# A change to a kernel

A Trainium2 kernel in raw Bass for eight cores. Each change is traced through the code before it is run; then its result is given, and at the end why.

## The inputs

From the reference program:

~~~python
D_MODEL = 2048
BATCH = 4
SEQ = 2048
DEPTH = 1
CHUNK = 64
D_CONV = D_MODEL // 2
CONV_K = 3
D_POOL = D_MODEL // 2
POOL_WINDOWS = (2, 4, 8, 16)
N_POOL_GROUPS = len(POOL_WINDOWS)
POOL_GROUP_W = D_POOL // N_POOL_GROUPS
POOL_GROUP_OUT = D_MODEL // N_POOL_GROUPS
D_FF = ((8 * D_MODEL // 3 + 255) // 256) * 256
D_IN = 3 * D_CONV + D_POOL + 2 * D_MODEL
EPS = 1e-6
kernel_name = "hybrid_shortconv_multipool_gated_block"
def setup_inputs(seed: int = 0) -> dict:
    key = jax.random.key(seed)
    ks = jax.random.split(key, 16)
    f32 = jnp.float32
    L = DEPTH
    nrm = lambda k, shape, fan_in: jax.random.normal(k, shape, f32) * (fan_in ** -0.5)
    return {
        "x": jax.random.normal(ks[0], (BATCH, SEQ, D_MODEL), f32),
        "norm1_g": 1.0 + 0.02 * jax.random.normal(ks[1], (L, D_MODEL), f32),
        "w_in": nrm(ks[2], (L, D_MODEL, D_IN), D_MODEL),
        "b_gate": 0.01 * jax.random.normal(ks[3], (L, 2 * D_MODEL), f32),
        "conv_w": nrm(ks[4], (L, CONV_K, D_CONV), CONV_K),
        "conv_b": 0.01 * jax.random.normal(ks[5], (L, D_CONV), f32),
        "w_a_out": nrm(ks[6], (L, D_CONV, D_MODEL), D_CONV),
        "w_pool": nrm(ks[7], (L, N_POOL_GROUPS, POOL_GROUP_W, POOL_GROUP_OUT), POOL_GROUP_W),
        "pool_scale": 1.0 + 0.02 * jax.random.normal(ks[8], (L, D_MODEL), f32),
        "w_o": nrm(ks[9], (L, D_MODEL, D_MODEL), D_MODEL),
        "norm2_g": 1.0 + 0.02 * jax.random.normal(ks[10], (L, D_MODEL), f32),
        "w_ffn_gate": nrm(ks[11], (L, D_MODEL, D_FF), D_MODEL),
        "w_ffn_up": nrm(ks[12], (L, D_MODEL, D_FF), D_MODEL),
        "w_ffn_down": nrm(ks[13], (L, D_FF, D_MODEL), D_FF),
        "final_g": 1.0 + 0.02 * jax.random.normal(ks[14], (D_MODEL,), f32),
    }
~~~

## The kernel

This version passes the check below. Parts that the changes do not touch are left out, as marked.

~~~python
from contextlib import ExitStack
from collections import deque
import numpy as np
import concourse.bass as bass
import concourse.mybir as mybir
from concourse.bass_utils import run_bass_kernel_spmd
F32 = mybir.dt.float32
BF16 = mybir.dt.bfloat16
I32 = mybir.dt.int32
AF = mybir.ActivationFunctionType
ALU = mybir.AluOpType
NCORES = 8
D = 2048
T = 1024
H = 16
TT = T + H
DI = 8192
NB = 16
NF = 44
EPS = 1e-6
POOL_W = (2, 4, 8, 16)
CHUNKS = (4, 8, 8, 8, 8, 8)
F0 = [sum(CHUNKS[:c]) for c in range(len(CHUNKS))]
NCH = len(CHUNKS)
KB = 256
NPL = 2
XH = NB * H
XT = NB * 512
def dn_groups(c):
    return 16 // CHUNKS[c]
# ... lines 31 to 44 left out
UNITS = unit_plan()
def job_plan():
    jobs = [(u, 4096) for u in UNITS[:16]]
    for j in range(16):
        jobs += [(("gate", j), 4096), (("mix", j), 1280)]
    return jobs + [(u, 4096) for u in UNITS[32:]]
JOBS = job_plan()
JOFF = {}
# ... lines 53 to 56 left out
WTOTAL = _o
def pack_weights(inputs):
# ... lines 59 to 66 left out
    def kv(a):
        return a.reshape(a.shape[0] // 128, 128, a.shape[1]).transpose(1, 0, 2).reshape(128, -1)
    def quad(m1, c1, m2, c2):
        a = m1[:, c1 * 128:(c1 + 1) * 128]
        b = m2[:, c2 * 128:(c2 + 1) * 128]
        return np.concatenate([kv(a[:1024]), kv(a[1024:]), kv(b[:1024]), kv(b[1024:])], axis=1)
# ... lines 73 to 109 left out
    def __init__(self, h):
        self.h = h
        self.count = 0
class Res:
    def __init__(self, name, psum=False):
        self.name = name
        self.psum = psum
        self.reset()
    def reset(self):
        self.w = []
        self.r = []
        self.pr = []
    def tokens(self):
        return self.w + self.r + self.pr
class Emitter:
    def __init__(self, nc):
        self.nc = nc
        self.sems = []
        self.res = []
        self.cur = None
        self.eng = None
        self.waited = {}
        self.engsem = {}
    def sem(self, h):
        s = Sem(h)
        self.sems.append(s)
        return s
    def resource(self, name, psum=False):
        r = Res(name, psum)
        self.res.append(r)
        return r
    def begin_pass(self, name, eng):
        self.cur = name
        self.eng = eng
        self.waited = {}
        for s in self.sems:
            s.count = 0
        for r in self.res:
            r.reset()
    def wait_tokens(self, engname, toks):
        if self.cur != engname:
            return
        need = {}
        for (s, v) in toks:
            if need.get(s, 0) < v:
                need[s] = v
        for s, v in need.items():
            if self.waited.get(s, 0) >= v:
                continue
            self.eng.wait_ge(s.h, v)
            self.waited[s] = v
    def hand(self, new, olds):
        if isinstance(new, (list, tuple)):
            for n in new:
                self.hand(n, olds)
            return
        toks = [t for o in olds for t in o.tokens()]
        best = {}
        for (s, v) in toks + new.pr:
            if best.get(s, 0) < v:
                best[s] = v
        new.pr = list(best.items())
    def op(self, engname, fn, reads=(), writes=(), sem=None, inc=1):
        toks = []
        own = self.engsem.get(engname)
        for r in reads:
            toks += r.w
            if r.psum:
                toks += [t for t in r.r if t[0] is not own]
        for w in writes:
            toks += w.w + w.r + w.pr
        self.wait_tokens(engname, toks)
        ins = fn(self.eng) if self.cur == engname else None
        s = sem if sem is not None else self.engsem[engname]
        s.count += inc
        if ins is not None:
            ins.then_inc(s.h, inc)
        tok = (s, s.count)
        for r in reads:
            r.r.append(tok)
        for w in writes:
            if w.r:
                w.pr = w.r
                w.r = []
                w.w = [tok]
            else:
                w.w.append(tok)
        return tok
def build_nc():
    nc = bass.Bass("TRN2", target_bir_lowering=False)
    def din(name, shape, dt=F32):
        return nc.dram_tensor(name, list(shape), dt, kind="ExternalInput").ap()
# ... lines 202 to 205 left out
    out_d = nc.dram_tensor("out", [128, 2 * XT], F32, kind="ExternalOutput").ap()
    out_v = out_d.rearrange("p (h b t) -> p h b t", h=2, b=NB)
    with ExitStack() as es:
        def sb(name, shape, dt):
            return es.enter_context(nc.sbuf_tensor(name, shape, dt))
        arena = sb("arena", [128, 204 * KB], F32)
        prm = sb("prm", [128, 128], F32)
        ones = sb("ones", [128, 128], F32)
        halo = sb("halo", [128, 256], BF16)
        rh = sb("rh", [128, 16], F32)
# ... lines 216 to 219 left out
        hc16 = sb("hc16", [128, 16], F32)
        ps = es.enter_context(nc.psum_tensor("ps", [128, 4096], F32))
        nsem = [0]
        def hsem():
            nsem[0] += 1
            return es.enter_context(nc.semaphore("sm%d" % nsem[0]))
        em = Emitter(nc)
        engh = {k: hsem() for k in ("act", "dve", "pe", "pool")}
        em.engsem = {k: em.sem(h) for k, h in engh.items()}
        def dsem():
            return em.sem(hsem())
        s_h, s_p, s_c = dsem(), dsem(), dsem()
        s_x = [dsem() for _ in range(8)]
        s_x1 = [dsem() for _ in range(16)]
        s_o = [dsem() for _ in range(NB)]
        s_slot = [dsem() for _ in range(3)]
        s_ex = [dsem() for _ in range(2)]
        block = es.enter_context(nc.Block())
        ab = arena[:, :].bitcast(BF16)
        def fa(kb, n, o=0):
            a = int(kb * KB) + o
            return arena[:, a:a + n]
        def ba(kb, n, o=0):
            a = int(kb * KB) * 2 + o
            return ab[:, a:a + n]
        def kt(ap):
            return ap.rearrange("p (k t) -> p k t", t=512)
        RAW = [156, 164, 172]
        PCS = [180 + 2 * i for i in range(6)]
        PCS1 = PCS + [112 + 2 * i for i in range(4)]
        TB = 192
        HB = {"11": 0, "12": 8, "21": 16, "22": 24, "s4": 32, "s1": 40, "s6": 48}
        MB = {"11": 64, "12": 72, "21": 80, "22": 88, "s4": 96, "s1": 104, "s6": 112}
        ALIAS = {"s3": "12", "s7": "21"}
        x1v = fa(0, 2 * XT).rearrange("p (h b t) -> p h b t", h=2, b=NB)
        xsv = fa(64, 2 * XT).rearrange("p (h b t) -> p h b t", h=2, b=NB)
        Hv = {k: kt(ba(b, 4096)) for k, b in HB.items()}
        Mv = {k: kt(ba(b, 4096)) for k, b in MB.items()}
        for k_, a_ in ALIAS.items():
            Hv[k_] = Hv[a_]
            Mv[k_] = Mv[a_]
        bu = ba(120, 8192).rearrange("p (k t) -> p k t", t=T)
        plv = [ba(136, 4096).rearrange("p (k t) -> p k t", t=T), ba(56, 4096).rearrange("p (k t) -> p k t", t=T)]
        R2 = [fa(64, 1040), fa(64, 1040, 1040)]
        R3 = [fa(64, 1024, 2080), fa(64, 1024, 3104)]
        V1 = [fa(64, 1040, 4128), fa(64, 1040, 5168)]
        P1 = fa(64, 1040, 6208)
        P2 = fa(64, 1040, 7248)
        gtB = [fa(144, 512), fa(146, 512)]
        exb = [ba(148, 1280), ba(148, 1280, 1280)]
        tS = [fa(TB + 6 * p, 512) for p in range(2)]
        tD = [fa(TB + 6 * p + 2, 512) for p in range(2)]
        tE = [fa(TB + 6 * p + 4, 512) for p in range(2)]
        sqr = [fa(128 + 2 * i, 512) for i in range(8)]
        xh = fa(144, 256)
        sqh = fa(145, 256)
        rT = [fa(148, 512), fa(150, 512)]
        warmz = ba(153, 512)
        xgv = ba(120, 8192).rearrange("p (b t) -> p b t", t=512)
        S2 = fa(152, 1024).rearrange("p (h t) -> p h t", h=2)
        SF = fa(120, 1024).rearrange("p (h t) -> p h t", h=2)
        hTh = halo[:, :].rearrange("p (k t) -> p k t", t=16)
        PW = lambda c: prm[:, c:c + 1]
        G1, G2, GF = 80, 96, 112
        def bank(b):
            return ps[:, b * 512:(b + 1) * 512]
        res = em.resource
        R = {nm: res(nm) for nm in ["prm", "ones", "pos", "cnt", "inv", "tmp16", "hc16", "halo", "xh", "sqh", "rh",
                                    "P1", "P2", "bu", "warm"]}
        r_pl = [res("pl%d" % i) for i in range(2)]
        r_bank = [res("bank%d" % i, True) for i in range(8)]
        r_xs = [res("xs%d" % i) for i in range(8)]
        r_sqr = [res("sqr%d" % i) for i in range(8)]
        r_rT = [res("rT%d" % i) for i in range(2)]
        r_H = {k: [res("H%s_%d" % (k, i)) for i in range(8)] for k in HB}
        r_M = {k: [res("M%s_%d" % (k, i)) for i in range(8)] for k in MB}
        r_N = {k: [res("N%s_%d" % (k, i)) for i in range(8)] for k in MB}
        for d_ in (r_H, r_M, r_N):
            for k_, a_ in ALIAS.items():
                d_[k_] = d_[a_]
        r_raw = [{q: res("raw%d_%s" % (i, q)) for q in ("11", "12", "21", "22")} for i in range(3)]
        r_pc = {o: res("pc%d" % o) for o in PCS1}
        r_ex = [res("ex%d" % i) for i in range(2)]
        r_tS = [res("tS%d" % i) for i in range(2)]
        r_tD = [res("tD%d" % i) for i in range(2)]
        r_tE = [res("tE%d" % i) for i in range(2)]
        r_R2 = [res("R2%d" % i) for i in range(2)]
        r_R3 = [res("R3%d" % i) for i in range(2)]
        r_V = [res("V%d" % i) for i in range(2)]
        r_gB = [res("gB%d" % i) for i in range(2)]
        r_x1 = [[res("x1_%d_%d" % (h, b)) for b in range(NB)] for h in range(2)]
        r_xg = [res("xg%d" % b) for b in range(NB)]
        r_S = [res("S%d" % h) for h in range(2)]
        r_SF = [res("SF%d" % h) for h in range(2)]
        r_out = [res("out%d" % b) for b in range(NB)]
        r_act = [{k: res("act%d%s" % (i, k)) for k in HB} for i in range(5)]
        for d_ in r_act:
            for k_, a_ in ALIAS.items():
                d_[k_] = d_[a_]
        AO = {"11": 0, "12": 1, "21": 2, "22": 3, "s4": 4, "s1": 5, "s6": 6, "s3": 1, "s7": 2}
        def actv(slot, op):
            return ba(120 + 7 * slot + AO[op], 512)
        def program():
            def act(fn, reads, writes):
                em.op("act", fn, reads, writes)
            def dve(fn, reads, writes):
                em.op("dve", fn, reads, writes)
            def tt(out, a, b, op, reads, writes, eng="dve"):
                em.op(eng, lambda e: e.tensor_tensor(out=out, in0=a, in1=b, op=op), reads, writes)
            def acopy(out, a, reads, writes):
                em.op("act", lambda e: e.copy(out=out, in_=a), reads, writes)
            def stt(out, a, s, b, op0, op1, reads, writes, eng="dve"):
                em.op(eng, lambda e: e.scalar_tensor_tensor(out=out, in0=a, scalar=s, in1=b, op0=op0, op1=op1), reads,
                      writes)
            def func(out, a, f, reads, writes, **kw):
                em.op("act", lambda e: e.activation(out=out, in_=a, func=f, **kw), reads, writes)
            def spdma(out, a, reads, writes, sem):
                em.op("sp", lambda e: e.dma_start(out=out, in_=a), reads, writes, sem=sem, inc=16)
            def mmg(out, lhs, rhs, n, start, reads, writes):
                def f(e):
                    ins = None
                    for k in range(n):
                        ins = e.matmul(out, lhs(k), rhs(k), start=(start and k == 0), stop=(k == n - 1),
                                       skip_group_check=True)
                    return ins
                em.op("pe", f, reads, writes)
            rawq = lambda n: r_raw[n % 3]
            def quadv(n):
                v = ba(RAW[n % 3], 4096).rearrange("p (q k c) -> p q k c", q=4, k=8)
                return {"11": v[:, 0], "12": v[:, 1], "21": v[:, 2], "22": v[:, 3]}
            issued = {"n": 0}
            def issue():
                n = issued["n"]
                if n >= len(UNITS):
                    return
                issued["n"] = n + 1
                off, sz = JOFF[UNITS[n]]
                em.op("pool", lambda e: e.dma_start(out=ba(RAW[n % 3], sz), in_=wpack[:, off:off + sz]),
                      writes=list(rawq(n).values()), sem=s_slot[n % 3], inc=16)
            def issue_mix(j):
                if j >= 16:
                    return
                off, sz = JOFF[("mix", j)]
                if j < 2:
                    em.hand(r_ex[j], r_rT + [R["warm"]])
                em.op("pool", lambda e: e.dma_start(out=exb[j % 2], in_=wpack[:, off:off + sz]), writes=[r_ex[j % 2]],
                      sem=s_ex[j % 2], inc=16)
            ring = {"list": PCS1, "n": 0}
            def take(n):
                p = [ring["list"][(ring["n"] + q) % len(ring["list"])] for q in range(n)]
                ring["n"] += n
                return p
            ASPEC = [("s5", "11", "12", ALU.add), ("s1", "11", "22", ALU.add), ("s2", "21", "22", ALU.add),
                     ("s7", "12", "22", ALU.subtract), ("s6", "21", "11", ALU.subtract)]
            BSPEC = [("s4", "21", "11", ALU.subtract), ("s1", "11", "22", ALU.add), ("s6", "11", "12", ALU.add),
                     ("s3", "12", "22", ALU.subtract), ("s7", "21", "22", ALU.add)]
            queue = deque()
            wsum = {}
            sqc = {"n": 0}
            def prep(n):
                if n >= len(UNITS) or UNITS[n][0] == "ff" and UNITS[n][1] == 0 and UNITS[n][2] < NPL:
                    return
                if n == 16:
                    ring["list"] = PCS
                    ring["n"] = 0
                q, rq = quadv(n), rawq(n)
                place = n >= 16
                pcs = take(3 if place else 5)
                ops = {"11": (q["11"], rq["11"]), "22": (q["22"], rq["22"])}
                for i, (name, a, c, op) in enumerate(ASPEC):
                    if place and i >= 3:
                        t = {"s7": "12", "s6": "21"}[name]
                        dst, rd = q[t], rq[t]
                    else:
                        dst, rd = ba(pcs[i], 1024).rearrange("p (k c) -> p k c", k=8), r_pc[pcs[i]]
                    ops[name] = (dst, rd)
                    queue.append(lambda dst=dst, rd=rd, a=a, c=c, op=op: tt(dst, q[a], q[c], op, [rq[a], rq[c]], [rd]))
                wsum[n] = ops
            def pump(n):
                for _ in range(min(n, len(queue))):
                    queue.popleft()()
            PSPEC = [(0, "s5", "22", True), (1, "22", "s4", True), (2, "s1", "s1", True), (0, "11", "s3", False),
                     (1, "s2", "11", False), (2, "s7", "s7", False), (0, "s6", "s6", False)]
            def products(n, k0, nk, banks, mv, mr):
                ops = wsum[n]
                out = []
                for (bi, wn, bn, st) in PSPEC:
                    w, rw = ops[wn]
                    def go(B=banks[bi], w=w, rw=rw, bn=bn, st=st):
                        mmg(bank(B), lambda k: w[:, k0 + k, :], lambda k: mv(bn, k), nk, st, [rw] + mr(bn), [r_bank[B]])
                    out.append(go)
                return out
            def run_group(prods, urg, carry, left=0, extra=None):
                for s in range(7):
                    prods[s]()
                    if extra and s in extra:
                        extra[s]()
                    for c in (carry if s == 0 else urg[s - 1]):
                        c()
                    pump(-(-len(queue) // (7 - s + 7 * left)))
                return urg[6]
            gctr = {"n": 0}
            def parity():
                p = gctr["n"] % 2
                gctr["n"] += 1
                return p, (3 * p, 3 * p + 1, 3 * p + 2)
            def common(par, bk):
                X, Y, Z = bk
                return {
                    0: [lambda: acopy(tS[par], bank(X), [r_bank[X]], [r_tS[par]])],
                    1: [lambda: tt(tD[par], bank(Y), tS[par], ALU.subtract, [r_bank[Y], r_tS[par]], [r_tD[par]])],
                    2: [lambda: tt(tS[par], bank(Z), tD[par], ALU.add, [r_bank[Z], r_tD[par]], [r_tS[par]])],
                    3: [],
                    4: [lambda: tt(tS[par], tS[par], bank(Y), ALU.subtract, [r_tS[par], r_bank[Y]], [r_tS[par]])],
                    5: [], 6: [],
                }
            def c11(par, Z, dst=None, rdst=None):
                dst, rdst = (tD[par], r_tD[par]) if dst is None else (dst, rdst)
                return lambda: tt(dst, bank(Z), tD[par], ALU.add, [r_bank[Z], r_tD[par]], [rdst])
            def c22(par, X, dst=None, rdst=None):
                dst, rdst = (tS[par], r_tS[par]) if dst is None else (dst, rdst)
                return lambda: tt(dst, bank(X), tS[par], ALU.add, [r_bank[X], r_tS[par]], [rdst])
            dve(lambda e: e.memset(warmz, 0.0), [], [R["warm"]])
            dve(lambda e: e.memset(ones[:, :], 1.0), [], [R["ones"]])
            def warm(n):
                def f(e):
                    ins = None
                    for _ in range(n):
                        ins = e.matmul(bank(7), warmz[:, 0:128], warmz, start=True, stop=True)
                    return ins
                em.op("pe", f, reads=[R["warm"]], writes=[r_bank[7]])
            spdma(xh, x_d[:, 0:XH], [], [R["xh"]], s_h)
            spdma(prm[:, :], prm_d[:, :], [], [R["prm"]], s_c)
            for q in range(8):
                h, b0 = divmod(q * 4, NB)
                spdma(xsv[:, h, b0:b0 + 4, :], x_d[:, XH + q * 2048:XH + (q + 1) * 2048], [], [r_xs[q]], s_x[q])
                if q == 3:
                    spdma(pos_sb[:, :], pos16[:, :], [], [R["pos"]], s_p)
            em.wait_tokens("pool", [t for r_ in r_xs[0:2] for t in r_.w])
            issue()
            em.wait_tokens("pool", [t for r_ in r_xs[0:4] for t in r_.w])
            issue()
            em.wait_tokens("pool", [t for r_ in r_xs[0:6] for t in r_.w])
            issue()
            warm(24)
            def ones_mm(out, rhs, start, stop, reads, writes):
                em.op("pe", lambda e: e.matmul(out, ones[:, :], rhs, start=start, stop=stop, skip_group_check=True),
                      [R["ones"]] + reads, writes)
            func(sqh, xh, AF.Square, [R["xh"]], [R["sqh"]])
            for b in range(NB):
                ones_mm(bank(6)[:, 0:16], sqh[:, b * 16:(b + 1) * 16], b == 0, b == NB - 1, [R["sqh"]], [r_bank[6]])
            def rstd(dst, src, rsrc, rdst):
                func(dst, src, AF.Sqrt, rsrc, rdst, scale=1.0 / D, bias=EPS)
                dve(lambda e: e.reciprocal(out=dst, in_=dst), rdst, rdst)
            def squares(h):
                for b in range(NB):
                    n = h * NB + b
                    func(sqr[n % 8], xsv[:, h, b, :], AF.Square, [r_xs[n // 4]], [r_sqr[n % 8]])
                    ones_mm(bank(4 + h), sqr[n % 8], b == 0, b == NB - 1, [r_sqr[n % 8]], [r_bank[4 + h]])
                    if b % 4 == 3 and h == 0:
                        warm(2)
            def scale1(h):
                for b in range(NB):
                    k, kk = ("1" if b < 8 else "2") + str(h + 1), b % 8
                    rx = r_xs[(h * NB + b) // 4]
                    if b % 4 == 3:
                        i = sqc["n"] % 2
                        sqc["n"] += 1
                        func(tE[i], xsv[:, h, b, :], AF.Copy, [rx, R["prm"]], [r_tE[i]], scale=PW(G1 + b))
                        tt(Hv[k][:, kk, :], tE[i], rT[h], ALU.mult, [r_tE[i], r_rT[h]], [r_H[k][kk]], "pool")
                        continue
                    stt(Hv[k][:, kk, :], xsv[:, h, b, :], PW(G1 + b), rT[h], ALU.mult, ALU.mult,
                        [rx, r_rT[h], R["prm"]], [r_H[k][kk]])
            squares(0)
            rstd(rh[:, :], bank(6)[:, 0:16], [r_bank[6]], [R["rh"]])
            for b in range(NB):
                stt(hTh[:, b, :], xh[:, b * 16:(b + 1) * 16], PW(G1 + b), rh[:, :], ALU.mult, ALU.mult,
                    [R["xh"], R["rh"], R["prm"]], [R["halo"]])
            rstd(rT[0], bank(4), [r_bank[4]], [r_rT[0]])
            scale1(0)
            def conv_tail(j, s):
                func(R3[s], R2[s][:, 16:1040], AF.Identity, [r_R2[s], R["prm"]], [r_R3[s]], scale=PW(48 + j),
                     bias=PW(56 + j))
                for sh, pc in ((2, 32 + j), (1, 40 + j)):
                    queue.appendleft(lambda sh=sh, pc=pc: stt(
                        R3[s], R2[s][:, 16 - sh:1040 - sh], PW(pc), R3[s], ALU.mult, ALU.add,
                        [r_R2[s], r_R3[s], R["prm"]], [r_R3[s]]))
            def halo_mm(n, B):
                q, rq = quadv(n), rawq(n)
                def f(e):
                    ins = None
                    for n_, (x0, x1_) in enumerate((("11", "12"), ("21", "22"))):
                        for k in range(16):
                            w = q[x0 if k < 8 else x1_]
                            ins = e.matmul(bank(B)[:, 16 * n_:16 * n_ + 16], w[:, k % 8, :], hTh[:, k, :],
                                           start=(k == 0), stop=(k == 15))
                    return ins
                em.op("pe", f, reads=list(rq.values()) + [R["halo"]], writes=[r_bank[B]])
            def halo_cv(B, s):
                acopy(hc16[:, :], bank(B)[:, 0:16], [r_bank[B]], [R["hc16"]])
                tt(R2[s][:, 0:16], bank(B)[:, 16:32], hc16[:, :], ALU.mult, [r_bank[B], R["hc16"]], [r_R2[s]])
            def std_mm(n, wsel, B, mv, rm):
                q, rq = quadv(n), rawq(n)
                for k in range(16):
                    kq = wsel + ("1" if k < 8 else "2")
                    em.op("pe", lambda e, k=k, kq=kq: e.matmul(bank(B), q[kq][:, k % 8, :], mv(k), start=(k == 0),
                                                               stop=(k == 15)), [rq[kq], rm(k)], [r_bank[B]])
            def hmv(h):
                return (lambda k: Hv[("1" if k < 8 else "2") + str(h + 1)][:, k % 8, :],
                        lambda k: r_H[("1" if k < 8 else "2") + str(h + 1)][k % 8])
            def std_ew(s, half, Bc, Bv, p):
                acopy(tE[p], bank(Bc), [r_bank[Bc]], [r_tE[p]])
                tt(R2[s][:, 16 + half * 512:528 + half * 512], bank(Bv), tE[p], ALU.mult, [r_bank[Bv], r_tE[p]],
                   [r_R2[s]])
            for r_ in r_R2 + r_R3:
                em.hand(r_, r_xs[0:4])
            for r_ in r_V + [R["P1"], R["P2"]] + [r_pc[o] for o in PCS1[6:]]:
                em.hand(r_, r_xs)
            halo_mm(0, 2)
            std_mm(0, "1", 0, *hmv(0))
            std_mm(0, "2", 1, *hmv(0))
            squares(1)
            rstd(rT[1], bank(5), [r_bank[5]], [r_rT[1]])
            halo_mm(1, 3)
            std_mm(1, "1", 6, *hmv(0))
            std_mm(1, "2", 7, *hmv(0))
            scale1(1)
            halo_cv(2, 0)
            std_ew(0, 0, 0, 1, 0)
            halo_cv(3, 1)
            std_ew(1, 0, 6, 7, 1)
            def hsum(spec):
                name, a, c, op = spec
                for k in range(0, 8, 4):
                    s = slice(k, k + 4)
                    tt(Hv[name][:, s, :], Hv[a][:, s, :], Hv[c][:, s, :], op, r_H[a][s] + r_H[c][s], r_H[name][s])
            std_mm(0, "1", 2, *hmv(1))
            std_mm(0, "2", 3, *hmv(1))
            std_mm(1, "1", 4, *hmv(1))
            std_mm(1, "2", 5, *hmv(1))
            hsum(BSPEC[0])
            prep(2)
            pump(2)
            std_ew(0, 1, 2, 3, 0)
            issue()
            hsum(BSPEC[1])
            conv_tail(0, 0)
            pump(2)
            pump(3)
            std_ew(1, 1, 4, 5, 1)
            issue()
            hsum(BSPEC[2])
            hsum(BSPEC[3])
            hsum(BSPEC[4])
            conv_tail(1, 1)
            em.hand(R["bu"], r_sqr[0:4])
            em.hand(r_pl[0], r_sqr[4:8])
            for r_ in r_gB:
                em.hand(r_, [R["xh"], R["sqh"]])
            for g, w in enumerate(POOL_W):
                dve(lambda e, g=g, w=w: e.tensor_scalar(out=cnt_sb[:, g * 16:(g + 1) * 16], in0=pos_sb[:, :],
                                                        scalar1=float(w), scalar2=None, op0=ALU.min),
                    [R["pos"]], [R["cnt"]])
            dve(lambda e: e.reciprocal(out=inv_sb[:, :], in_=cnt_sb[:, :]), [R["cnt"]], [R["inv"]])
            def pool_tail(j, s, g):
                bufs = [(P1, R["P1"]), (P2, R["P2"])]
                cur, rc = V1[s], r_V[s]
                sh = 1
                for step in range(g + 1):
                    dst, rd = bufs[step % 2]
                    lo = 2 * sh - 1
                    queue.append(lambda dst=dst, rd=rd, cur=cur, rc=rc, lo=lo, sh=sh: tt(
                        dst[:, lo:TT], cur[:, lo:TT], cur[:, lo - sh:TT - sh], ALU.add, [rc], [rd]))
                    cur, rc = dst, rd
                    sh *= 2
                w = POOL_W[g]
                dst, rd = plv[j // 4][:, j % 4, :], r_pl[j // 4]
                def fin(cur=cur, rc=rc):
                    stt(dst, cur[:, H:TT], 1.0 / w, V1[s][:, H:TT], ALU.mult, ALU.subtract, [rc, r_V[s]], [rd])
                    tt(tmp16[:, :], cur[:, H:H + 16], inv_sb[:, g * 16:(g + 1) * 16], ALU.mult, [rc, R["inv"]],
                       [R["tmp16"]])
                    tt(dst[:, 0:16], tmp16[:, :], V1[s][:, H:H + 16], ALU.subtract, [R["tmp16"], r_V[s]], [rd])
                queue.append(fin)
            hv = lambda bn, k: Hv[bn][:, k, :]
            hr = lambda bn: r_H[bn]
            carry = []
            for n in range(2, 16):
                kind, idx = UNITS[n]
                par, bk = parity()
                X, Y, Z = bk
                prods = products(n, 0, 8, bk, hv, hr)
                urg = common(par, bk)
                prep(n + 1)
                if kind == "cv":
                    s = idx % 2
                    halo_mm(n, 6 + s)
                    urg[0].append(lambda s=s: halo_cv(6 + s, s))
                    urg[3].append(lambda X=X, par=par: acopy(tE[par], bank(X), [r_bank[X]], [r_tE[par]]))
                    urg[5].append(c11(par, Z))
                    urg[6] += [c22(par, X),
                               lambda s=s, par=par, Y=Y: tt(R2[s][:, 16:528], bank(Y), tD[par], ALU.mult,
                                                            [r_bank[Y], r_tD[par]], [r_R2[s]]),
                               lambda s=s, par=par: tt(R2[s][:, 528:1040], tE[par], tS[par], ALU.mult,
                                                       [r_tE[par], r_tS[par]], [r_R2[s]]),
                               lambda s=s, idx=idx: conv_tail(idx, s)]
                elif kind == "b":
                    j0, j1 = 2 * idx, 2 * idx + 1
                    urg[3].append(lambda X=X, j0=j0: tt(bu[:, j0, 512:1024], bank(X), R3[0][:, 512:1024], ALU.mult,
                                                        [r_bank[X], r_R3[0]], [R["bu"]]))
                    urg[4].append(lambda Y=Y, j1=j1: tt(bu[:, j1, 0:512], bank(Y), R3[1][:, 0:512], ALU.mult,
                                                        [r_bank[Y], r_R3[1]], [R["bu"]]))
                    urg[5].append(c11(par, Z))
                    urg[5].append(lambda par=par, j0=j0: tt(bu[:, j0, 0:512], tD[par], R3[0][:, 0:512], ALU.mult,
                                                            [r_tD[par], r_R3[0]], [R["bu"]]))
                    urg[6].append(c22(par, X))
                    urg[6].append(lambda par=par, j1=j1: tt(bu[:, j1, 512:1024], tS[par], R3[1][:, 512:1024], ALU.mult,
                                                            [r_tS[par], r_R3[1]], [R["bu"]]))
                else:
                    halo_mm(n, 6)
                    for s in range(2):
                        urg[0].append(lambda s=s: acopy(V1[s][:, 0:16], bank(6)[:, 16 * s:16 * s + 16], [r_bank[6]],
                                                        [r_V[s]]))
                    urg[3].append(lambda X=X: acopy(V1[0][:, 528:1040], bank(X), [r_bank[X]], [r_V[0]]))
                    urg[4].append(lambda Y=Y: acopy(V1[1][:, 16:528], bank(Y), [r_bank[Y]], [r_V[1]]))
                    urg[5].append(c11(par, Z, V1[0][:, 16:528], r_V[0]))
                    urg[6].append(c22(par, X, V1[1][:, 528:1040], r_V[1]))
                    urg[6].append(lambda idx=idx: pool_tail(2 * idx, 0, idx))
                    urg[6].append(lambda idx=idx: pool_tail(2 * idx + 1, 1, idx))
                carry = run_group(prods, urg, carry)
                issue()
                if n == 13:
                    issue_mix(0)
                if n == 14:
                    issue_mix(1)
            handed = {"mg": False}
            mtmp = r_V + r_R2 + r_R3 + [R["P1"], R["P2"]] + [r_pc[o] for o in PCS1[6:]]
            def msum(spec, kk, v, rv):
                name, a, c, op = spec
                tt(v[name][:, kk, :], v[a][:, kk, :], v[c][:, kk, :], op, [rv[a][kk], rv[c][kk]], [rv[name][kk]])
            def mix_parts(j, par):
                wa = exb[j % 2][:, 0:1024].rearrange("p (k c) -> p k c", k=8)
                wp = exb[j % 2][:, 1024:1280].rearrange("p (k c) -> p k c", k=2)
                g = j // 4
                kh, kk = ("1", j) if j < 8 else ("2", j - 8)
                def ya(half):
                    def pe():
                        mmg(bank(6), lambda k: wa[:, k, :], lambda k: bu[:, k, half * 512:half * 512 + 512], 8, True,
                            [r_ex[j % 2], R["bu"]], [r_bank[6]])
                    sg, rs = (tD[par], r_tD[par]) if half == 0 else (tE[par], r_tE[par])
                    def ew():
                        tt(sg, bank(6), sg, ALU.mult, [r_bank[6], rs], [rs])
                    return pe, ew
                def yb(half):
                    def pe():
                        pv, rp = plv[g // 2], r_pl[g // 2]
                        mmg(bank(7), lambda k: wp[:, k, :],
                            lambda k: pv[:, 2 * (g % 2) + k, half * 512:half * 512 + 512], 2, True, [r_ex[j % 2], rp],
                            [r_bank[7]])
# ... lines 678 to 693 left out
            for n in range(16, 32):
                j = n - 16
                par, bk = parity()
                X, Y, Z = bk
# ... lines 698 to 738 left out
            em.hand(r_S, r_ex + r_gB)
            def addx(h, b, src, rsrc, eng="dve"):
                return lambda: tt(x1v[:, h, b, :], src, x1v[:, h, b, :], ALU.add, rsrc + [r_x1[h][b]], [r_x1[h][b]],
                                  eng)
            def residual(par, bk, j):
                X, Y, Z = bk
# ... lines 745 to 762 left out
            def to_xg(b):
                func(xgv[:, b, :], x1v[:, 0, b, :], AF.Copy, [r_x1[0][b], R["prm"]], [r_xg[b]], scale=PW(G2 + b))
# ... lines 765 to 767 left out
                    def go(h=h, b=b, i=i):
                        if xg and h == 0:
                            to_xg(b)
                        if last and i == 3:
                            return
                        square(h, b, S, rS, first and i in (0, 1), engs[i])
# ... lines 774 to 791 left out
            def stats(S, rS, eng_last):
                ones_mm(bank(6), S[:, 0, :], True, True, [rS[0]], [r_bank[6]])
                i = square(1, 15, S, rS, False, "pe")
                ones_mm(bank(7), S[:, 1, :], True, False, [rS[1]], [r_bank[7]])
                ones_mm(bank(7), tE[i], False, True, [r_tE[i]], [r_bank[7]])
                for h in range(2):
                    rstd(S[:, h, :], bank(6 + h), [r_bank[6 + h]], [rS[h]])
# ... lines 799 to 819 left out
            def plain1(f, Bg, Bu, p):
                tt(tD[p], bank(Bg), S2[:, 0, :], ALU.mult, [r_bank[Bg], r_S[0]], [r_tD[p]])
                func(tD[p], tD[p], AF.Silu, [r_tD[p]], [r_tD[p]])
                tt(tS[p], bank(Bu), S2[:, 0, :], ALU.mult, [r_bank[Bu], r_S[0]], [r_tS[p]])
                o = "11" if f % 2 == 0 else "21"
                tt(actv(slot_of(0), o), tS[p], tD[p], ALU.mult, [r_tS[p], r_tD[p]], [r_act[slot_of(0)][o]])
            def plain2(f, Bg, Bu, p):
                func(tS[p], bank(Bg), AF.Silu, [r_bank[Bg]], [r_tS[p]])
                o = "12" if f % 2 == 0 else "22"
                tt(actv(slot_of(0), o), bank(Bu), tS[p], ALU.mult, [r_bank[Bu], r_tS[p]], [r_act[slot_of(0)][o]])
            def nmv(h):
                return (lambda k: Mv[("1" if k < 8 else "2") + str(h + 1)][:, k % 8, :],
                        lambda k: r_N[("1" if k < 8 else "2") + str(h + 1)][k % 8])
            def nsum(spec):
                name, a, c, op = spec
                for k in range(0, 8, 4):
                    s = slice(k, k + 4)
                    tt(Mv[name][:, s, :], Mv[a][:, s, :], Mv[c][:, s, :], op, r_N[a][s] + r_N[c][s], r_N[name][s])
# ... lines 838 to 857 left out
            def act_sums(slot, odd):
                for i in ((0, 1, 3, 4) if odd else (2,)):
                    name, a, c, op = BSPEC[i]
                    ra = r_act[slot]
                    tt(actv(slot, name), actv(slot, a), actv(slot, c), op, [ra[a], ra[c]], [ra[name]])
# ... lines 863 to 869 left out
            for n in range(N0 + NPL, len(UNITS)):
# ... lines 871 to 873 left out
                if u[0] == "ff":
# ... lines 875 to 878 left out
                    X, Y, Z = bk
# ... lines 880 to 915 left out
            for b in range(NB):
# ... lines 917 to 923 left out
                spdma(out_v[:, :, b, :], x1v[:, :, b, :], rr, [r_out[b]], s_o[b])
            em.wait_tokens("sp", [t for r_ in r_out for t in r_.w])
        @block.sync
        def _(e):
            em.begin_pass("sp", e)
            program()
        @block.scalar
        def _(e):
            em.begin_pass("act", e)
            program()
        @block.vector
        def _(e):
            em.begin_pass("dve", e)
            program()
        @block.gpsimd
        def _(e):
            em.begin_pass("pool", e)
            program()
        @block.tensor
        def _(e):
            em.begin_pass("pe", e)
            program()
    return nc
def make_in_maps(inputs):
    f = lambda a: np.ascontiguousarray(np.asarray(a, dtype=np.float32))
    x = f(inputs["x"])
    B, S, _ = x.shape
# ... lines 951 to 963 left out
        xh = np.zeros((H, D), np.float32)
# ... lines 965 to 976 left out
def kernel(**inputs):
    in_maps, (B, S) = make_in_maps(inputs)
    nc = build_nc()
    res = run_bass_kernel_spmd(nc, in_maps, core_ids=list(range(NCORES)))
    out = np.stack([np.asarray(r["out"]).reshape(128, 2, NB, 512).transpose(1, 3, 2, 0).reshape(T, D)
                    for r in res.results], axis=0)
    return out.reshape(B, S, D).astype(np.float32)
~~~

## The check

Each version is built for the chip and then run in the instruction-level simulator with its race detector on. The run must end, and the outputs must be finite and agree with the reference within bounds. A version can fail by a data race, a semaphore race, a deadlock, NaN or inf, wrong values, a read of memory that it has not written, or a refusal by the build. The simulator fills memory that was never written with NaN and refuses most reads of bytes that still belong to an earlier tile.

## Change 1, to the kernel above

~~~diff
--- before.py
+++ after.py
@@ -252,7 +252,7 @@
         MB = {"11": 64, "12": 72, "21": 80, "22": 88, "s4": 96, "s1": 104, "s6": 112}
         ALIAS = {"s3": "12", "s7": "21"}
         x1v = fa(0, 2 * XT).rearrange("p (h b t) -> p h b t", h=2, b=NB)
-        xsv = fa(64, 2 * XT).rearrange("p (h b t) -> p h b t", h=2, b=NB)
+        xsv = fa(64.25, 2 * XT).rearrange("p (h b t) -> p h b t", h=2, b=NB)
         Hv = {k: kt(ba(b, 4096)) for k, b in HB.items()}
         Mv = {k: kt(ba(b, 4096)) for k, b in MB.items()}
         for k_, a_ in ALIAS.items():
@@ -262,6 +262,9 @@
         plv = [ba(136, 4096).rearrange("p (k t) -> p k t", t=T), ba(56, 4096).rearrange("p (k t) -> p k t", t=T)]
         R2 = [fa(64, 1040), fa(64, 1040, 1040)]
         R3 = [fa(64, 1024, 2080), fa(64, 1024, 3104)]
+        R2e = [fa(56, 1040), fa(56, 1040, 1040)]
+        R3e = [fa(128.25, 1024), fa(128.25, 1024, 1024)]
+        xsg = [ba(32, 8192).rearrange("p (b t) -> p b t", t=512), ba(136.5, 8192).rearrange("p (b t) -> p b t", t=512)]
         V1 = [fa(64, 1040, 4128), fa(64, 1040, 5168)]
         P1 = fa(64, 1040, 6208)
         P2 = fa(64, 1040, 7248)
@@ -270,11 +273,11 @@
         tS = [fa(TB + 6 * p, 512) for p in range(2)]
         tD = [fa(TB + 6 * p + 2, 512) for p in range(2)]
         tE = [fa(TB + 6 * p + 4, 512) for p in range(2)]
-        sqr = [fa(128 + 2 * i, 512) for i in range(8)]
-        xh = fa(144, 256)
-        sqh = fa(145, 256)
-        rT = [fa(148, 512), fa(150, 512)]
-        warmz = ba(153, 512)
+        sqr = [fa(180 + 2 * i, 512) for i in range(4)]
+        xh = fa(48, 256)
+        sqh = fa(49, 256)
+        warmz = ba(50, 512)
+        S1 = fa(52, 1024).rearrange("p (h t) -> p h t", h=2)
         xgv = ba(120, 8192).rearrange("p (b t) -> p b t", t=512)
         S2 = fa(152, 1024).rearrange("p (h t) -> p h t", h=2)
         SF = fa(120, 1024).rearrange("p (h t) -> p h t", h=2)
@@ -289,8 +292,11 @@
         r_pl = [res("pl%d" % i) for i in range(2)]
         r_bank = [res("bank%d" % i, True) for i in range(8)]
         r_xs = [res("xs%d" % i) for i in range(8)]
-        r_sqr = [res("sqr%d" % i) for i in range(8)]
-        r_rT = [res("rT%d" % i) for i in range(2)]
+        r_sqr = [res("sqr%d" % i) for i in range(4)]
+        r_S1 = [res("S1_%d" % i) for i in range(2)]
+        r_xsg = [[res("xsg%d_%d" % (h, b)) for b in range(NB)] for h in range(2)]
+        r_R2e = [res("R2e%d" % i) for i in range(2)]
+        r_R3e = [res("R3e%d" % i) for i in range(2)]
         r_H = {k: [res("H%s_%d" % (k, i)) for i in range(8)] for k in HB}
         r_M = {k: [res("M%s_%d" % (k, i)) for i in range(8)] for k in MB}
         r_N = {k: [res("N%s_%d" % (k, i)) for i in range(8)] for k in MB}
@@ -361,7 +367,7 @@
                     return
                 off, sz = JOFF[("mix", j)]
                 if j < 2:
-                    em.hand(r_ex[j], r_rT + [R["warm"]])
+                    em.hand(r_ex[j], r_xsg[1])
                 em.op("pool", lambda e: e.dma_start(out=exb[j % 2], in_=wpack[:, off:off + sz]), writes=[r_ex[j % 2]],
                       sem=s_ex[j % 2], inc=16)
             ring = {"list": PCS1, "n": 0}
@@ -455,55 +461,24 @@
                 spdma(xsv[:, h, b0:b0 + 4, :], x_d[:, XH + q * 2048:XH + (q + 1) * 2048], [], [r_xs[q]], s_x[q])
                 if q == 3:
                     spdma(pos_sb[:, :], pos16[:, :], [], [R["pos"]], s_p)
+            issue()
             em.wait_tokens("pool", [t for r_ in r_xs[0:2] for t in r_.w])
             issue()
             em.wait_tokens("pool", [t for r_ in r_xs[0:4] for t in r_.w])
-            issue()
-            em.wait_tokens("pool", [t for r_ in r_xs[0:6] for t in r_.w])
             issue()
             warm(24)
             def ones_mm(out, rhs, start, stop, reads, writes):
                 em.op("pe", lambda e: e.matmul(out, ones[:, :], rhs, start=start, stop=stop, skip_group_check=True),
                       [R["ones"]] + reads, writes)
-            func(sqh, xh, AF.Square, [R["xh"]], [R["sqh"]])
-            for b in range(NB):
-                ones_mm(bank(6)[:, 0:16], sqh[:, b * 16:(b + 1) * 16], b == 0, b == NB - 1, [R["sqh"]], [r_bank[6]])
             def rstd(dst, src, rsrc, rdst):
                 func(dst, src, AF.Sqrt, rsrc, rdst, scale=1.0 / D, bias=EPS)
                 dve(lambda e: e.reciprocal(out=dst, in_=dst), rdst, rdst)
-            def squares(h):
-                for b in range(NB):
-                    n = h * NB + b
-                    func(sqr[n % 8], xsv[:, h, b, :], AF.Square, [r_xs[n // 4]], [r_sqr[n % 8]])
-                    ones_mm(bank(4 + h), sqr[n % 8], b == 0, b == NB - 1, [r_sqr[n % 8]], [r_bank[4 + h]])
-                    if b % 4 == 3 and h == 0:
-                        warm(2)
-            def scale1(h):
-                for b in range(NB):
-                    k, kk = ("1" if b < 8 else "2") + str(h + 1), b % 8
-                    rx = r_xs[(h * NB + b) // 4]
-                    if b % 4 == 3:
-                        i = sqc["n"] % 2
-                        sqc["n"] += 1
-                        func(tE[i], xsv[:, h, b, :], AF.Copy, [rx, R["prm"]], [r_tE[i]], scale=PW(G1 + b))
-                        tt(Hv[k][:, kk, :], tE[i], rT[h], ALU.mult, [r_tE[i], r_rT[h]], [r_H[k][kk]], "pool")
-                        continue
-                    stt(Hv[k][:, kk, :], xsv[:, h, b, :], PW(G1 + b), rT[h], ALU.mult, ALU.mult,
-                        [rx, r_rT[h], R["prm"]], [r_H[k][kk]])
-            squares(0)
-            rstd(rh[:, :], bank(6)[:, 0:16], [r_bank[6]], [R["rh"]])
-            for b in range(NB):
-                stt(hTh[:, b, :], xh[:, b * 16:(b + 1) * 16], PW(G1 + b), rh[:, :], ALU.mult, ALU.mult,
-                    [R["xh"], R["rh"], R["prm"]], [R["halo"]])
-            rstd(rT[0], bank(4), [r_bank[4]], [r_rT[0]])
-            scale1(0)
             def conv_tail(j, s):
-                func(R3[s], R2[s][:, 16:1040], AF.Identity, [r_R2[s], R["prm"]], [r_R3[s]], scale=PW(48 + j),
-                     bias=PW(56 + j))
+                c2, r2, c3, r3 = (R2e[s], r_R2e[s], R3e[s], r_R3e[s]) if j < 2 else (R2[s], r_R2[s], R3[s], r_R3[s])
+                func(c3, c2[:, 16:1040], AF.Identity, [r2, R["prm"]], [r3], scale=PW(48 + j), bias=PW(56 + j))
                 for sh, pc in ((2, 32 + j), (1, 40 + j)):
                     queue.appendleft(lambda sh=sh, pc=pc: stt(
-                        R3[s], R2[s][:, 16 - sh:1040 - sh], PW(pc), R3[s], ALU.mult, ALU.add,
-                        [r_R2[s], r_R3[s], R["prm"]], [r_R3[s]]))
+                        c3, c2[:, 16 - sh:1040 - sh], PW(pc), c3, ALU.mult, ALU.add, [r2, r3, R["prm"]], [r3]))
             def halo_mm(n, B):
                 q, rq = quadv(n), rawq(n)
                 def f(e):
@@ -515,67 +490,100 @@
                                            start=(k == 0), stop=(k == 15))
                     return ins
                 em.op("pe", f, reads=list(rq.values()) + [R["halo"]], writes=[r_bank[B]])
-            def halo_cv(B, s):
+            def halo_cv(B, s, c2, r2):
                 acopy(hc16[:, :], bank(B)[:, 0:16], [r_bank[B]], [R["hc16"]])
-                tt(R2[s][:, 0:16], bank(B)[:, 16:32], hc16[:, :], ALU.mult, [r_bank[B], R["hc16"]], [r_R2[s]])
+                tt(c2[:, 0:16], bank(B)[:, 16:32], hc16[:, :], ALU.mult, [r_bank[B], R["hc16"]], [r2])
             def std_mm(n, wsel, B, mv, rm):
                 q, rq = quadv(n), rawq(n)
                 for k in range(16):
                     kq = wsel + ("1" if k < 8 else "2")
                     em.op("pe", lambda e, k=k, kq=kq: e.matmul(bank(B), q[kq][:, k % 8, :], mv(k), start=(k == 0),
                                                                stop=(k == 15)), [rq[kq], rm(k)], [r_bank[B]])
-            def hmv(h):
-                return (lambda k: Hv[("1" if k < 8 else "2") + str(h + 1)][:, k % 8, :],
-                        lambda k: r_H[("1" if k < 8 else "2") + str(h + 1)][k % 8])
+            def smv(h):
+                return lambda k: xsg[h][:, k, :], lambda k: r_xsg[h][k]
+            def sq_add(h, b):
+                rx = r_xs[(h * NB + b) // 4]
+                func(xsg[h][:, b, :], xsv[:, h, b, :], AF.Copy, [rx, R["prm"]], [r_xsg[h][b]], scale=PW(G1 + b))
+                if b == 0:
+                    func(S1[:, h, :], xsv[:, h, b, :], AF.Square, [rx], [r_S1[h]])
+                    return
+                i = b % 4
+                func(sqr[i], xsv[:, h, b, :], AF.Square, [rx], [r_sqr[i]])
+                tt(S1[:, h, :], S1[:, h, :], sqr[i], ALU.add, [r_S1[h], r_sqr[i]], [r_S1[h]])
+            def scale1(h, b):
+                k, kk = ("1" if b < 8 else "2") + str(h + 1), b % 8
+                stt(Hv[k][:, kk, :], xsv[:, h, b, :], PW(G1 + b), S1[:, h, :], ALU.mult, ALU.mult,
+                    [r_xs[(h * NB + b) // 4], r_S1[h], R["prm"]], [r_H[k][kk]])
             def std_ew(s, half, Bc, Bv, p):
-                acopy(tE[p], bank(Bc), [r_bank[Bc]], [r_tE[p]])
-                tt(R2[s][:, 16 + half * 512:528 + half * 512], bank(Bv), tE[p], ALU.mult, [r_bank[Bv], r_tE[p]],
-                   [r_R2[s]])
-            for r_ in r_R2 + r_R3:
-                em.hand(r_, r_xs[0:4])
-            for r_ in r_V + [R["P1"], R["P2"]] + [r_pc[o] for o in PCS1[6:]]:
-                em.hand(r_, r_xs)
-            halo_mm(0, 2)
-            std_mm(0, "1", 0, *hmv(0))
-            std_mm(0, "2", 1, *hmv(0))
-            squares(1)
-            rstd(rT[1], bank(5), [r_bank[5]], [r_rT[1]])
-            halo_mm(1, 3)
-            std_mm(1, "1", 6, *hmv(0))
-            std_mm(1, "2", 7, *hmv(0))
-            scale1(1)
-            halo_cv(2, 0)
-            std_ew(0, 0, 0, 1, 0)
-            halo_cv(3, 1)
-            std_ew(1, 0, 6, 7, 1)
+                tt(tE[p], bank(Bc), S1[:, half, :], ALU.mult, [r_bank[Bc], r_S1[half]], [r_tE[p]])
+                tt(tD[p], bank(Bv), S1[:, half, :], ALU.mult, [r_bank[Bv], r_S1[half]], [r_tD[p]])
+                tt(R2e[s][:, 16 + half * 512:528 + half * 512], tE[p], tD[p], ALU.mult, [r_tE[p], r_tD[p]], [r_R2e[s]])
             def hsum(spec):
                 name, a, c, op = spec
                 for k in range(0, 8, 4):
                     s = slice(k, k + 4)
                     tt(Hv[name][:, s, :], Hv[a][:, s, :], Hv[c][:, s, :], op, r_H[a][s] + r_H[c][s], r_H[name][s])
-            std_mm(0, "1", 2, *hmv(1))
-            std_mm(0, "2", 3, *hmv(1))
-            std_mm(1, "1", 4, *hmv(1))
-            std_mm(1, "2", 5, *hmv(1))
+            func(sqh, xh, AF.Square, [R["xh"]], [R["sqh"]])
+            for w in (128, 64, 32, 16):
+                tt(sqh[:, 0:w], sqh[:, 0:w], sqh[:, w:2 * w], ALU.add, [R["sqh"]], [R["sqh"]])
+            ones_mm(bank(6)[:, 0:16], sqh[:, 0:16], True, True, [R["sqh"]], [r_bank[6]])
+            rstd(rh[:, :], bank(6)[:, 0:16], [r_bank[6]], [R["rh"]])
+            xh3 = xh.rearrange("p (b t) -> p b t", t=16)
+            tt(xh3, xh3, prm[:, G1:G1 + 16].unsqueeze(2).to_broadcast([128, 16, 16]), ALU.mult, [R["xh"], R["prm"]],
+               [R["xh"]])
+            tt(hTh, xh3, rh[:, :].unsqueeze(1).to_broadcast([128, 16, 16]), ALU.mult, [R["xh"], R["rh"]], [R["halo"]])
+            for b in range(NB):
+                sq_add(0, b)
+            std_mm(0, "1", 0, *smv(0))
+            std_mm(0, "2", 1, *smv(0))
+            halo_mm(0, 2)
+            ones_mm(bank(4), S1[:, 0, :], True, True, [r_S1[0]], [r_bank[4]])
+            rstd(S1[:, 0, :], bank(4), [r_bank[4]], [r_S1[0]])
+            std_mm(1, "1", 6, *smv(0))
+            std_mm(1, "2", 7, *smv(0))
+            halo_mm(1, 3)
+            std_mm(0, "1", 5, *smv(1))
+            halo_cv(2, 0, R2e[0], r_R2e[0])
+            std_ew(0, 0, 0, 1, 0)
+            for b in range(NB):
+                sq_add(1, b)
+                scale1(0, b)
+                if b == 8:
+                    halo_cv(3, 1, R2e[1], r_R2e[1])
+                    std_ew(1, 0, 6, 7, 1)
+            std_mm(0, "2", 0, *smv(1))
+            ones_mm(bank(4), S1[:, 1, :], True, True, [r_S1[1]], [r_bank[4]])
+            rstd(S1[:, 1, :], bank(4), [r_bank[4]], [r_S1[1]])
+            std_mm(1, "1", 1, *smv(1))
+            std_mm(1, "2", 2, *smv(1))
+            for k in ("s4", "s1"):
+                em.hand(r_H[k], r_xsg[0])
+            em.hand(r_H["s6"], r_S1 + [R["xh"], R["sqh"], R["warm"]])
+            for o in PCS1[:4]:
+                em.hand(r_pc[o], r_sqr)
             hsum(BSPEC[0])
             prep(2)
             pump(2)
-            std_ew(0, 1, 2, 3, 0)
+            for b in list(range(8, NB)) + list(range(8)):
+                scale1(1, b)
+            pump(3)
+            std_ew(0, 1, 5, 0, 0)
             issue()
             hsum(BSPEC[1])
-            conv_tail(0, 0)
-            pump(2)
-            pump(3)
-            std_ew(1, 1, 4, 5, 1)
+            std_ew(1, 1, 1, 2, 1)
             issue()
             hsum(BSPEC[2])
             hsum(BSPEC[3])
+            conv_tail(0, 0)
+            conv_tail(1, 1)
+            pump(4)
             hsum(BSPEC[4])
-            conv_tail(1, 1)
-            em.hand(R["bu"], r_sqr[0:4])
-            em.hand(r_pl[0], r_sqr[4:8])
+            for r_ in r_R2 + r_R3 + r_V + [R["P1"], R["P2"]] + [r_pc[o] for o in PCS1[6:]]:
+                em.hand(r_, r_xs)
+            em.hand(R["bu"], r_xs + r_R3e)
+            em.hand(r_pl, r_xsg[1] + r_R2e + r_R3e)
             for r_ in r_gB:
-                em.hand(r_, [R["xh"], R["sqh"]])
+                em.hand(r_, r_xsg[1])
             for g, w in enumerate(POOL_W):
                 dve(lambda e, g=g, w=w: e.tensor_scalar(out=cnt_sb[:, g * 16:(g + 1) * 16], in0=pos_sb[:, :],
                                                         scalar1=float(w), scalar2=None, op0=ALU.min),
@@ -613,7 +621,7 @@
                 if kind == "cv":
                     s = idx % 2
                     halo_mm(n, 6 + s)
-                    urg[0].append(lambda s=s: halo_cv(6 + s, s))
+                    urg[0].append(lambda s=s: halo_cv(6 + s, s, R2[s], r_R2[s]))
                     urg[3].append(lambda X=X, par=par: acopy(tE[par], bank(X), [r_bank[X]], [r_tE[par]]))
                     urg[5].append(c11(par, Z))
                     urg[6] += [c22(par, X),
@@ -624,16 +632,16 @@
                                lambda s=s, idx=idx: conv_tail(idx, s)]
                 elif kind == "b":
                     j0, j1 = 2 * idx, 2 * idx + 1
-                    urg[3].append(lambda X=X, j0=j0: tt(bu[:, j0, 512:1024], bank(X), R3[0][:, 512:1024], ALU.mult,
-                                                        [r_bank[X], r_R3[0]], [R["bu"]]))
-                    urg[4].append(lambda Y=Y, j1=j1: tt(bu[:, j1, 0:512], bank(Y), R3[1][:, 0:512], ALU.mult,
-                                                        [r_bank[Y], r_R3[1]], [R["bu"]]))
+                    (c0, c1), (q0, q1) = (R3e, r_R3e) if idx == 0 else (R3, r_R3)
+                    def bmul(j, h, src, rs, c3, r3):
+                        sl = slice(h * 512, h * 512 + 512)
+                        return lambda: tt(bu[:, j, sl], src, c3[:, sl], ALU.mult, [rs, r3], [R["bu"]])
+                    urg[3].append(bmul(j0, 1, bank(X), r_bank[X], c0, q0))
+                    urg[4].append(bmul(j1, 0, bank(Y), r_bank[Y], c1, q1))
                     urg[5].append(c11(par, Z))
-                    urg[5].append(lambda par=par, j0=j0: tt(bu[:, j0, 0:512], tD[par], R3[0][:, 0:512], ALU.mult,
-                                                            [r_tD[par], r_R3[0]], [R["bu"]]))
+                    urg[5].append(bmul(j0, 0, tD[par], r_tD[par], c0, q0))
                     urg[6].append(c22(par, X))
-                    urg[6].append(lambda par=par, j1=j1: tt(bu[:, j1, 512:1024], tS[par], R3[1][:, 512:1024], ALU.mult,
-                                                            [r_tS[par], r_R3[1]], [R["bu"]]))
+                    urg[6].append(bmul(j1, 1, tS[par], r_tS[par], c1, q1))
                 else:
                     halo_mm(n, 6)
                     for s in range(2):
~~~

### Trace

1. The diff, in order.
 - `xsv` moves from 64 to 64.25 KiB. New: `R2e` at 56, `R3e` at 128.25, `xsg` at 32 and 136.5.
 - `sqr` shrinks to four buffers at 180. `xh`, `sqh`, `warmz` move to 48, 49, 50; `S1` is new at 52; `rT` goes.
 - Resources `r_S1`, `r_xsg`, `r_R2e`, `r_R3e` are added; `issue_mix` hands `r_ex` from `r_xsg[1]`.
 - The first `issue()` no longer waits on x; `squares` and the old `scale1` go; `conv_tail` picks the `e` buffers for j < 2.
 - Prologue: `smv`, `sq_add`, a per-block `scale1`, scaled `std_ew`, a folded halo sum; new order over banks 0, 1, 2, 3, 4, 5, 6, 7; new hands.
 - Loop: `halo_cv` takes its target; unit `b` index 0 reads `R3e`.

2. Do the new regions collide while both are live? `R2e` is 2 × 4160 B, so 56 to 64.125; `xsv` begins at 64.25. `xsv` is 64 KiB, ending at 128.25, where `R3e` begins, ending at 136.25. `xsg[1]` is 16 KiB, 136.5 to 152.5, below RAW at 156. `xsg[0]` is 32 to 48; `xh`, `sqh`, `warmz` and `S1` lie in 48 to 56. `sqr` is 180 to 188, above RAW's end at 180. No live overlap in the prologue.

3. Do later owners get the old tokens? `s4` and `s1` (32 to 48) take `r_xsg[0]`; `s6` (48 to 56) takes `S1`, `xh`, `sqh`, `warm`. `PCS1[:4]` (180 to 188) take `r_sqr` before `prep(2)`. `bu` takes xs and `R3e`; both pools take `xsg[1]`, `R2e`, `R3e`; `gB` and `ex` take `xsg[1]`. One pair gets no hand: `R2e[1]` is 60.0625 to 64.125 and `R2[0]` starts at 64, so 32 floats are shared. The ACT reader of `R2e[1]` precedes its DVE `stt` through the `R3e` token, and the `R2` writers are DVE as well. Where the first `cv` of the loop falls depends on `unit_plan`, which is left out; no finding is built on this.

4. Halo sum: does folding give the sum over b? `xh` is laid out as b*16+t; widths 128, 64, 32, 16 add the upper half onto the lower, leaving 16 columns of per-partition sums. One ones-matmul adds the partitions into bank 6. In-place tts have `out` equal to `in0` exactly, and `in1` is disjoint. `hTh` is then x·g·rh, with both SBUF inputs starting at partition 0. The arithmetic holds.

5. First half: who writes `xsg[0]` before `std_mm(0, "1", 0, *smv(0))`? `for b in range(NB): sq_add(0, b)` stands above it. With b = 0, ACT writes `xsg[0][:, 0, :]` and token `r_xsg[0][0].w`; b = 7 and b = 15 do the same. `std_mm` at k = 0, 7, 15 reads `r_xsg[0][k]`, so PE waits on ACT. `S1[0]` starts at b = 0 by ACT Square, and b = 1..15 add `sqr[b % 4]`, each waiting on its own token. Bank 4 then gives the sum, and the Sqrt that overwrites `S1[0]` waits for PE's read. This half is ordered.

6. Second half, the same question. The emission order is:
 `halo_mm(1, 3)`
 `std_mm(0, "1", 5, *smv(1))`
 `halo_cv(2, 0, R2e[0], r_R2e[0])`
 `std_ew(0, 0, 0, 1, 0)`
 `for b in range(NB): sq_add(1, b) ...`
 So the bank 5 matmuls are emitted before any `sq_add(1, b)`. Is there another writer of `xsg[1]` above? The only writer under that name is `func(xsg[h][:, b, :], ...)` in `sq_add`, called so far with h = 0 only.

7. Could a wait still save it? In `op`, a read collects `toks += r.w`. At k = 0, `r_xsg[1][0].w` is empty after `begin_pass` reset; at k = 7 and k = 15 likewise. PE gets only the raw-slot tokens and any bank token. It therefore runs 16 matmuls over 136.5 to 152.5 with no wait on ACT. Every engine builds the same list, so the PE pass cannot see the later write.

8. Do those bytes hold anything by then? Earlier writes are xs (ends 128.25), RAW (156 up), `sqr` (180 up) and the region below 56. `R3e` ends at 136.25 and is written later. `exb` and `gtB` come later. Hence the moving operand is memory nobody has written, filled with NaN.

9. Is it a race rather than that? The read leaves a PE token in `r_xsg[1][k].r`. When `sq_add(1, k)` is emitted, `writes` gathers `w.r`, so ACT waits for the matmul to complete. The pair is ordered, the wrong way round: read first on every schedule. Nor is there a cycle: PE waits for nothing from that write, and ACT waits for PE.

10. Follow-on, if the read were let through: bank 5 would become NaN. `std_ew(0, 1, 5, 0, 0)` would multiply it into `tE[0]` and `R2e[0][:, 528:1040]`, which feeds `conv_tail(0, 0)` and `bu`. The later matmuls, `std_mm(0, "2", 0, *smv(1))` and the unit 1 ones, stand after the `sq_add(1, b)` loop and are sound.

11. Other places, briefly. Raw slot 0 is refilled by `issue()` only after all unit 0 reads, slot 1 after unit 1's. Bank 0's reuse for half 1 waits on the DVE reader in `std_ew(0, 0, 0, 1, 0)`, emitted earlier. Removing the pool wait on `r_xs[0:6]` only frees weight loads into untouched RAW slots. `unsqueeze` and `to_broadcast` cannot be judged from the printed lines.

12. Weighing: the misplaced `std_mm(0, "1", 5, *smv(1))` reads never-written `xsg[1]` on every schedule, early in the prologue. The `R2e`/`R2` sliver is at most a possibility. The forecast is a failure by a read of unwritten memory; NaN in the result would be its consequence.

Verdict before the run: it reads memory that it has not written, or goes out of bounds (chance of passing: 3 in 100).

### Result

The version read memory that it had not written, or went out of bounds.

~~~text
RuntimeError: Attempt to read data for sbuf tensor arena (id: 6) accessed memory that's uninitialized
~~~

## Trying a fix

Steps 6 to 8 found this fault. The uninitialized bytes of `arena` in the message are `xsg[1]`, 136.5 to 152.5 KiB, read by `std_mm(0, "1", 5, *smv(1))`. That call must follow the loop of `sq_add(1, b)`, so that its reads collect the ACT tokens.

~~~diff
--- before.py
+++ after.py
@@ -543,5 +543,4 @@
             std_mm(1, "2", 7, *smv(0))
             halo_mm(1, 3)
-            std_mm(0, "1", 5, *smv(1))
             halo_cv(2, 0, R2e[0], r_R2e[0])
             std_ew(0, 0, 0, 1, 0)
@@ -552,4 +551,5 @@
                     halo_cv(3, 1, R2e[1], r_R2e[1])
                     std_ew(1, 0, 6, 7, 1)
+            std_mm(0, "1", 5, *smv(1))
             std_mm(0, "2", 0, *smv(1))
             ones_mm(bank(4), S1[:, 1, :], True, True, [r_S1[1]], [r_bank[4]])
~~~

Each bank 5 matmul now waits for its block of `xsg[1]`. Its consumer `std_ew(0, 1, 5, 0, 0)` and the refill of raw slot 0 still come later, and no bank or space is added. A second fault could have been hidden: the 32 floats shared by `R2e[1]` and `R2[0]`, or an overlap that rests on the left-out unit order. The printed hands and the DVE order speak for a pass. Chance of passing: 85 in 100.

The patched version passed the check.

The run confirms that the moved call was what stopped the failing version, and that nothing behind it fails the check; the patched version was not run on a chip. The patch cures the fault: PE now waits for ACT's writes of `xsg[1]`. It gives up no part of the change, since the matmuls had no valid operand in their earlier place. The forecast's remark on unit order rests on left-out lines, and the pass does not show what that order is.

## Why change 1 failed

The rule comes from the kernel's own code: in `op`, a read collects `toks += r.w`, so the emitter orders it only after writes emitted above it. Before the change, `scale1(1)` stood above every `std_mm` with `*hmv(1)`, so the second half's operands already carried tokens.

A chip would be harmed too (not run): PE would multiply whatever bytes lay there into bank 5, and `std_ew(0, 1, 5, 0, 0)` would carry them into `R2e[0]`.

The trace in hindsight. Steps 6 to 8 decided it, and they hold: the emission order, the tokens missing from `r_xsg[1]`, and the list of earlier writers. Step 9 rightly separated this from a race and from a deadlock.

Step 3 left the 32 floats shared by `R2e[1]` and `R2[0]` open because `unit_plan` is left out, but their order does not turn on it. `pump(4)` emits the last reads of `R2e[1]` on DVE, after the ACT read through the `R3e` token; its fourth `stt` then waits for the third's DVE token on `R3e[0]`, which covers these reads, and the printed writers of `R2[0]` are DVE operations emitted later, in the loop. The patched version has the same overlap, and the check did not object to it. The `to_broadcast` operands left open in step 11 also stand in the patched version, so the build accepts them.

To carry over. When a prologue is reordered in a kernel whose emitter takes waits from tokens already recorded, check for each moved read that the call writing its operand is emitted above it, for each half or buffer index separately.
